# A change to a kernel

A Trainium2 kernel in raw Bass. Each change is traced through the code before it is run; then its result is given, and at the end why.

## The inputs

From the reference program:

~~~python
D_MODEL = 1024
BATCH = 1
SEQ = 256
DEPTH = 2
N_HEADS = 16
HEAD_DIM = D_MODEL // N_HEADS
ROPE_THETA = 10000.0
N_MIXERS = 2
DN_ALPHA = (2 * DEPTH) ** 0.25
DN_BETA = (8 * DEPTH) ** -0.25
LN_EPS = 1e-5
NEG = -1e30
FORCE = 1e9
NSA_KV_GROUPS = 4
NSA_HPG = N_HEADS // NSA_KV_GROUPS
NSA_KV_DIM = NSA_KV_GROUPS * HEAD_DIM
NSA_CMP_LEN = 32
NSA_CMP_STRIDE = 16
NSA_CMP_HIDDEN = 256
NSA_SEL_BLOCK = 64
NSA_SEL_TOPN = 16
NSA_WINDOW = 512
NSA_QB = 64
NSA_IN_DIM = D_MODEL + 6 * NSA_KV_DIM + 3 * N_HEADS
MOBA_BLOCK = 256
MOBA_TOPK = 3
MOBA_QB = 16
MOBA_IN_DIM = 3 * D_MODEL
N_EXPERTS = 16
N_GROUPS = 4
EXPERTS_PER_GROUP = N_EXPERTS // N_GROUPS
TOP_K = 2
D_EXPERT = 512
N_NSA_LAYERS = (DEPTH + 1) // 2
N_MOBA_LAYERS = DEPTH // 2
kernel_name = 'nsa_moba_interleaved_grouped_moe_deepnorm'
~~~

The reference program's inputs, by name, type and shape:

~~~text
x: float32 [1, 256, 1024]
nsa_w_in: float32 [1, 1024, 2608]
nsa_w_out: float32 [1, 1024, 1024]
nsa_cmp_k_w1: float32 [1, 2048, 256]
nsa_cmp_k_w2: float32 [1, 256, 64]
nsa_cmp_v_w1: float32 [1, 2048, 256]
nsa_cmp_v_w2: float32 [1, 256, 64]
nsa_cmp_k_pos: float32 [1, 32, 64]
nsa_cmp_v_pos: float32 [1, 32, 64]
moba_w_in: float32 [1, 1024, 3072]
moba_w_out: float32 [1, 1024, 1024]
router_w: float32 [1024, 16]
router_bias: float32 [16]
moe_w_gate: float32 [2, 16, 1024, 512]
moe_w_up: float32 [2, 16, 1024, 512]
moe_w_down: float32 [2, 16, 512, 1024]
ln_g: float32 [2, 2, 1024]
ln_b: float32 [2, 2, 1024]
~~~

## The kernel

This version passes the check below. Parts that the changes do not touch are left out, as marked.

~~~python
from collections import namedtuple
from contextlib import ExitStack
import numpy as np
import concourse.bass as bass
from concourse import mybir
F32 = mybir.dt.float32
F32R = mybir.dt.float32r
BF16 = mybir.dt.bfloat16
I32 = mybir.dt.int32
ALU = mybir.AluOpType
ACT = mybir.ActivationFunctionType
AX = mybir.AxisListType
P = 128
D, S = 1024, 256
T = S // P
KJ = D // P
H, DH = 16, 64
G, HPG = 4, 4
UNIT = 512
# ... lines 20 to 22 left out
CL, CS = 32, 16
NC = (S - CL) // CS + 1
CH = 256
E, EG = 16, 4
# ... lines 27 to 29 left out
SLOTS = 64
ROUNDS = S // SLOTS
WBUF = 3
SLOT = 8
DUOS = PAIRS // 2
CONST = {}
# ... lines 36 to 42 left out
def constants():
    c = np.zeros((P, NCONST), np.float32)
    def put(name, a):
        at, n = CONST[name]
# ... lines 47 to 67 left out
    put("ccos", np.tile(cos, (G, 1)))
    put("csin", np.tile(sin, (G, 1)))
    m = np.full((S, CS), NEG, f)
    m[:, 0:NC] = np.where(end[None, :] <= np.arange(S)[:, None], 0.0, NEG)
    put("cmask", tiles(m))
    put("side", (p[:, None] // CS % 2 == np.arange(2)[None, :]) * 1.0)
    put("valid", tiles((np.arange(S) >= CL - 1)[:, None] * 1.0))
    put("slot", np.broadcast_to(np.arange(SLOTS) + 1, (P, SLOTS)))
# ... lines 76 to 82 stand in the diff
            return ctx.enter_context(nc.sbuf_tensor(name, shape, dt))
        def sem(name):
            return ctx.enter_context(nc.semaphore(name))
        ring = sb("ring", [P, SLOT, KJ * UNIT])
        wh = sb("wh", [P, WBUF, UNIT], F32R)
        wl = sb("wl", [P, WBUF, UNIT], F32R)
        cst = sb("cst", [P, NCONST])
        X = sb("X", [P, T, D])
        xh = sb("xh", [P, KJ, S], F32R)
        xl = sb("xl", [P, KJ, S], F32R)
        R2 = sb("R2", [P, T * D])
        R3 = sb("R3", [P, T * D])
# ... lines 95 to 99 left out
        rw = sb("rw", [P, KJ, E])
# ... lines 101 to 103 left out
        over = sb("over", [1, 2], I32)
        ps = ctx.enter_context(nc.psum_tensor("ps", [P, 8, 512], F32))
        def const(name):
            at, n = CONST[name]
            return cst[:, at:at + n]
        ident = const("ident")
        used = [0]
        def tiny(n):
            used[0] += n
            assert used[0] <= 832
# ... lines 114 to 120 stand in the diff
        rope_b = [R6[:, (2 + n) * UNIT:(3 + n) * UNIT] for n in range(2)]
        Pb = [R5[:, n * 768:(n + 1) * 768] for n in range(3)]
        PTb = [R6[:, n * 768:(n + 1) * 768].rearrange("p (a k) -> p a k", a=2) for n in range(2)]
# ... lines 124 to 126 left out
        raw = R2[:, :].rearrange("p (a g u c) -> p a g u c", a=T, g=2 * G, u=2)
# ... lines 128 to 148 left out
        nmax = tiny(8).rearrange("p (b a h) -> p b a h", b=2, a=T)
        coef = tiny(12).rearrange("p (b t a) -> p b t a", b=3, t=T)
        bst = tiny(T * 12).rearrange("p (a h s) -> p a h s", a=T, h=2)
        mv = tiny(T * 2).rearrange("p (a s) -> p a s", a=T)
        ve = tiny(T)
        half = tiny(T)
        rstd = tiny(T)
        rb = tiny(E)
# ... lines 157 to 167 stand in the diff
        gate = tiny(T * E).rearrange("p (a e) -> p a e", a=T)
        slot_gate = tiny(1)
        cmax = tiny(T * H)
        csum = tiny(T * H)
        x_in, ident_in, c_in, s_in = sem("x_in"), sem("ident_in"), sem("c_in"), sem("s_in")
# ... lines 173 to 181 left out
        L = LS(*(sem(n) for n in LS._fields))
        base = [LS(*[0] * len(LS._fields)),
                LS(xt=4, xh=4, xt_sb=4, proj=11, rope_mul=8, roped=8, copied=7, tr=8, tr_copied=8, s_done=16, mx=16, exp=16,
                   coef=16, scaled=16, pt=16, pt_sb=32, pv=16, ot_sb=8, mix=4, ln_in=32)]
        kcvc_t, stat_done, gelu, hg_t, hgt_sb, w2_done, kc_rope, kc_add, kct, kct_sb, v_blocks = (
            sem(n) for n in "kcvc_t stat_done gelu hg_t hgt_sb w2_done kc_rope kc_add kct kct_sb v_blocks".split())
        c_scored, c_less, c_exp, c_scaled, c_t, c_t_sb = (sem(f"cmp_{n}") for n in "scored less exp scaled t t_sb".split())
        LN = namedtuple("LN", "stats rstd x_ready")
# ... lines 190 to 198 stand in the diff
        XD = namedtuple("XD", "w " + " ".join(RD._fields) + " shift")
        spare = [XD(*(sem(f"{n}_more{l}") for n in XD._fields)) for l in range(2)]
        NSA_COLS = [1024, 1536, 2048, 0, 512]
# ... lines 202 to 211 left out
        def places_of_stream():
            slots, before, line = [], [], [(None, n) for n in range(SLOT)]
# ... lines 214 to 233 left out
        def wait_consumed(eng, what):
# ... lines 235 to 240 left out
            elif n in OUT:
                l, w = divmod(OUT.index(n), 2)
                eng.wait_ge(L.mix, base[l].mix + T + w + 1)
# ... lines 244 to 269 left out
        def _(sp):
# ... lines 271 to 278 left out
            def slot_free(what):
                if BEFORE[AT[what]]:
                    wait_consumed(sp, BEFORE[AT[what]])
                elif SLOT_OF[AT[what]] == SLOT:
                    l = what[1] // (6 * PAIRS)
                    sp.wait_ge(L.mix, base[l].mix + 2 * T)
# ... lines 285 to 303 left out
            def load_expert(n):
# ... lines 305 to 308 left out
                if in_halves(what):
                    if k == 5:
                        for h in range(2):
                            for e in range(2):
                                to = ("moe", n - 1 + e)
                                c = slice(2 * D * h, 2 * D * (h + 1))
                                sp.dma_start(in_slot(to)[:, c], expert_src(l, 2 * i + e, 2)[:, c]).then_inc(landing(to, h)[0], 16)
                    return
                sp.dma_start(in_slot(what), expert_src(l, 2 * i + k % 2, k // 2)).then_inc(landing(what, 0)[0], 16)
            def load_ln(k, signal):
                l, s = k // 2, k % 2
                sp.dma_start(lnw[:, 0], ln_g[l, s:s + 1].to_broadcast([P, D])).then_inc(signal, 16)
                sp.dma_start(lnw[:, 1], ln_b[l, s:s + 1].to_broadcast([P, D])).then_inc(signal, 16)
            def spare_rounds(rd, l):
                with sp.Fori(0, ROUNDS - 1) as rho:
                    with sp.Fori(0, PAIRS) as i:
                        experts = [sp.snap(2 * i), sp.snap(2 * i + 1)]
                        sp.wait_ge(rd.gathered, sp.snap(2 * i + 2 * PAIRS * rho + 1))
                        for k in range(3):
                            for e in range(2):
                                sp.dma_start(ring[:, 2 * k + e], expert_src(l, experts[e], k)).then_inc(rd.w, 16)
                    sp.wait_ge(rd.comb, 2 * T * PAIRS * (rho + 1))
                    sp.sem_inc(round_over, 1)
            sp.dma_start(X[:, :, :], x.rearrange("(a p) c -> p a c", p=P)).then_inc(x_in, 16)
            sp.dma_start(cst[:, 0:P], consts[:, 0:P]).then_inc(ident_in, 16)
            load_unit(0)
            sp.dma_start(cst[:, P:], consts[:, P:]).then_inc(c_in, 16)
            for s, (w2_, pos_) in enumerate(((cmp_kw2, cmp_kpos), (cmp_vw2, cmp_vpos))):
                sp.dma_start(w2[:, s], w2_.rearrange("(k p) n -> p k n", p=P)).then_inc(s_in, 16)
# ... lines 338 to 343 stand in the diff
            load_cmp(0, cmp_kw1)
            load_cmp(1, cmp_vw1)
            for u in range(3, 7):
                load_unit(u)
            for l in range(2):
                B, C = base[l], rbase[l]
# ... lines 350 to 355 left out
                sp.wait_ge(L.pt, B.pt + len(ITEMS[l]))
# ... lines 357 to 359 left out
                sp.wait_ge(N.x_ready, ready(2 * l, T - 1, 1))
# ... lines 361 to 363 left out
                sp.wait_ge(R.over, C.over + 1)
                most = sp.value_load(over[0:1, 0:1], min_val=0, max_val=S)
                with sp.If(most > SLOTS):
                    sp.wait_ge(main.comb, 2 * T * PAIRS * (l + 1))
                    spare_rounds(spare[l], l)
            for a in range(T):
                sp.wait_ge(N.x_ready, ready(3, a, 1))
                sp.dma_start(out[a * P:(a + 1) * P, :], X[:, a]).then_inc(out_done, 16)
            sp.wait_ge(out_done, 16 * T)
        def bc(ap, axis, n):
            ap = ap.unsqueeze(axis)
            shape = list(ap.shape)
            shape[axis] = n
            return ap.to_broadcast(shape)
# ... lines 378 to 380 left out
        def _(pe):
            mm, tp = nc.tensor.matmul, nc.tensor.transpose
            def transpose_tile(a, signal, bank, wait):
                for w in range(2):
                    wait(w)
                    for jj in range(4):
                        j = 4 * w + jj
                        last = tp(ps[:, bank + w, jj * P:(jj + 1) * P], X[:, a, j * P:(j + 1) * P], ident)
                    last.then_inc(signal, 1)
            def project(l, i):
                B = base[l]
                n = 2 * i
                if n >= 4:
                    if ropes(l, n - 3):
                        pe.wait_ge(L.rope_mul, B.rope_mul + ropes(l, n - 3))
                    if copies(l, n - 3):
                        pe.wait_ge(L.copied, B.copied + copies(l, n - 3))
                for j in range(KJ):
                    c = chunk(U0[l] + i, j)
                    pe.wait_ge(w_lo, c + 1)
                    for a in range(T):
                        to, tok = ps[:, (n + a) % 4, :], slice(a * P, (a + 1) * P)
# ... lines 403 to 409 left out
            def transpose_roped(l, r):
                B = base[l]
# ... lines 412 to 421 left out
            def scores(l, m):
                B = base[l]
                jq, br, jk, _ = ITEMS[l][m]
                if m == 0:
                    pe.wait_ge(L.tr_copied, B.tr_copied + 8)
                    pe.wait_ge(L.copied, B.copied + copies(l, LAST[l] - 1))
# ... lines 428 to 434 left out
                for t in range(T):
                    at, n = t * P, (t + 1) * P
# ... lines 437 to 440 left out
            def transpose_probs(l, m):
                B = base[l]
# ... lines 443 to 445 left out
                for a in range(2):
                    for b in range(3):
                        at = 384 * a + b * P
                        last = tp(ps[:, 4 + a, b * P:(b + 1) * P], Pb[m % 3][:, at:at + P], ident)
                last.then_inc(L.pt, 1)
            def times_v(l, m):
                B = base[l]
# ... lines 453 to 473 left out
            def compressed_scores():
                pe.wait_ge(kct_sb, 1)
                pe.wait_ge(v_blocks, 1)
                for a in range(2):
                    mm(ps[:, 6 + a, 0:T * P], identb[:, :], bc(cmaskb[:, :, :], 2, H // 2), start=True, stop=False,
                       skip_group_check=True)
                for t in range(T):
                    for jq in range(H // 2):
                        for a in range(2):
                            h, g = slice(64 * a, 64 * a + 64), 2 * (jq // 4) + a
                            at = t * P + jq * CS
# ... lines 485 to 487 left out
            def compressed_probs_transposed():
                pe.wait_ge(c_scaled, 1)
                for u in range(2):
                    for t in range(T):
                        at = (t * 2 + u) * P
# ... lines 493 to 513 left out
            def mix_out(l, a, w, js):
                B, u = base[l], OUT[2 * l + w]
                for j in js:
                    if a == 0 and w == 0:
                        pe.wait_ge(L.ot_sb, B.ot_sb + j + 1)
                    if a == 0 and j % 4 == 0:
                        pe.wait_ge(*landing(("unit", u), j // 4))
                    last = mm(ps[:, 2 * a + w, :], OT[j][:, a * P:(a + 1) * P],
                              in_slot(("unit", u))[:, j * UNIT:(j + 1) * UNIT],
                              start=False, stop=(j == KJ - 1), skip_group_check=True)
                if j == KJ - 1:
                    last.then_inc(L.mix, 1)
# ... lines 526 to 546 stand in the diff
                    for k in range(2):
                        last = mm(ps[:, bank, at * n:(at + 1) * n], Xp[k][:, a, j, :],
                                  Pm[:, a].rearrange("p e c -> p (e c)")[:, 0:n],
                                  start=(at == 0 and a == 0 and k == 0), stop=(a == T - 1 and k == 1), skip_group_check=True)
                return last
            def gather(rd, bank, js, n):
                for at, j in enumerate(js):
# ... lines 554 to 559 left out
            def to_hidden(to, xe, at, slots, done, parts=()):
# ... lines 561 to 566 left out
                last.then_inc(done, 1)
# ... lines 568 to 575 left out
            def from_hidden(rd, slots, order, second=None):
                for n, (k, w) in enumerate(order):
                    if second and n == 4:
                        for to in second:
                            pe.wait_ge(*landing(to, 1))
                    for e in range(2):
                        at = (2 * k + w) * UNIT
# ... lines 583 to 594 left out
            def experts(l):
                rd = main
                pe.wait_ge(rd.onehot, DUOS * l + 1)
                for bank in range(4):
                    gather_tile(bank, (2 * bank, 2 * bank + 1), 4 * SLOTS, 1).then_inc(rd.gathered, 1)
                for i in range(PAIRS):
# ... lines 601 to 605 left out
                    for w, done in ((0, rd.gate_done), (1, rd.up_done)):
# ... lines 607 to 610 left out
                        to_hidden(w, XeT[i // 2 % 2], P * (i % 2), slots[2 * w:2 * w + 2], done,
                                  [((rd.xe, rd.xa)[p % 2], 2 * g + 1 + p // 2) for p in range(4)] if w == 0 and i % 2 == 0
                                  else ())
                        if w == 0:
                            pe.wait_ge(rd.gp, g + 1)
                            if i:
                                pe.wait_ge(rd.y_lo, 2 * n)
# ... lines 618 to 624 stand in the diff
                    transpose_hidden(rd)
                    if more:
                        pe.wait_ge(rd.onehot, g + 2)
                        gather(rd, 1, (2 * part, 2 * part + 1), 4 * SLOTS)
# ... lines 629 to 663 left out
            for l in range(2):
                B, C = base[l], rbase[l]
                for a in range(T):
                    transpose_tile(a, L.xt, 2 * a, (lambda w: pe.wait_ge(x_in, 16)) if l == 0 else
                                   (lambda w: pe.wait_ge(N.x_ready, ready(1, a, w))))
                pe.wait_ge(L.xt_sb, B.xt_sb + 4)
                project(l, 0)
                project(l, 1)
                if l == 0:
                    pe.wait_ge(L.copied, B.copied + 2)
# ... lines 674 to 704 left out
                    for a in range(T):
                        for j in range(KJ):
                            for k, (xs, ws) in enumerate(((xh, wh), (xh, wl), (xl, wh))):
                                cols = ws[:, GATES % WBUF, j * 3 * H:(j + 1) * 3 * H]
                                last = mm(ps[:, 10 % 4, a * 64:a * 64 + 3 * H], xs[:, j, a * P:(a + 1) * P], cols,
# ... lines 710 to 716 stand in the diff
                        for k in range(2):
                            last = mm(ps[:, 6, (1 + u) * DH:(2 + u) * DH], vcols[:, k, u],
                                      w2[:, 1, k, :], start=(k == 0), stop=(k == 1))
# ... lines 720 to 723 left out
                    tp(ps[:, 7, 256:320], kcr[0:64, :], ident[0:64, 0:64]).then_inc(kct, 1)
# ... lines 725 to 727 left out
                        transpose_roped(1, r + 1)
                        project(1, 2 + r // 2)
# ... lines 730 to 753 stand in the diff
                most = pe.value_load(over[0:1, 0:1], min_val=0, max_val=S)
                with pe.If(most > SLOTS):
                    with pe.Fori(0, ROUNDS - 1) as rho:
                        spare_round(spare[l], rho)
# ... lines 758 to 766 stand in the diff
                    act.wait_ge(*landing(("unit", u), j // 4))
                wait_buffer(act, c)
                copy(wh[:, c % WBUF], in_slot(("unit", u))[:, j * UNIT:(j + 1) * UNIT]).then_inc(w_hi, 1)
            def tr_copy(l, r):
                B = base[l]
                act.wait_ge(L.tr, B.tr + r + 1)
                a = r % 2
                if l == 0 and r < 4:
                    dst, n = kT[:, 2 * (r // 2):2 * (r // 2) + 2, a * P:(a + 1) * P], 2
                elif l == 0:
                    dst, n = qT[:, 4 * (r // 2 - 2):4 * (r // 2 - 1), a * P:(a + 1) * P], 4
                else:
                    d = qT if r < 4 else kT
                    dst, n = d[:, 4 * (r // 2 % 2):4 * (r // 2 % 2) + 4, a * P:(a + 1) * P], 4
                copy(dst, ps[:, 4 + r % 2, 0:n * P].rearrange("p (b t) -> p b t", b=n)).then_inc(L.tr_copied, 1)
            def copy_rows(rd, xe, bank, js, n):
                copy(xe[:, js.start:js.stop, 0:n], ps[:, bank, :].rearrange("p (j c) -> p j c", c=n)).then_inc(rd.xa, 1)
            def silu(rd):
                nc.scalar.activation(sg, ps[:, 0, :], ACT.Silu).then_inc(rd.silu, 1)
            def scale_y(rd, w):
                nc.scalar.activation(Yp[0][w], ps[:, 2 + w, :], ACT.Copy, scale=slot_gate).then_inc(rd.y_hi, 1)
# ... lines 788 to 817 left out
            for l in range(2):
                B, C = base[l], rbase[l]
                for n in range(4):
                    act.wait_ge(L.xt, B.xt + n + 1)
# ... lines 822 to 824 left out
                if l == 0:
                    for i in range(5):
                        for j in range(KJ):
                            split_hi(i, j)
                            if i == 1 and j in (1, 3):
                                n = j // 2
                                act.wait_ge(L.proj, B.proj + n + 1)
                                copy(raw[:, n], bc(ps[:, n, :].rearrange("p (g c) -> p g c", g=2 * G), 2, 2)).then_inc(L.copied, 1)
# ... lines 833 to 835 left out
                            if i in (2, 3) and j in (4, 7):
# ... lines 837 to 839 left out
                                c = 256 * (n // 2 - 1)
                                copy(V[0][:, n % 2, c:c + 256], ps[:, n % 4, 256:512]).then_inc(L.copied, 1)
# ... lines 842 to 848 stand in the diff
                    act.wait_ge(hg_t, 1)
                    copy(hgT, ps[:, 7, 0:2 * P].rearrange("p (k c) -> p k c", k=2)[:, :, 0:64]).then_inc(hgt_sb, 1)
                    for k in range(2):
                        copy(vcols[:, k].rearrange("p u (i c) -> p u i c", i=4),
                             bc(ps[:, 7, k * P + 64:(k + 1) * P].rearrange("p (u c) -> p u c", u=2), 2, 4)).then_inc(hgt_sb, 1)
                    act.wait_ge(L.proj, B.proj + 11)
                    nc.scalar.activation(gates, ps[:, 2, 0:128].rearrange("p (a h) -> p a h", a=T)[:, :, 0:3 * H],
                                         ACT.Sigmoid).then_inc(L.copied, 1)
# ... lines 857 to 859 left out
                    copy(kcT, ps[:, 7, 256:320]).then_inc(kct_sb, 1)
                else:
                    def values(c):
                        act.wait_ge(L.proj, B.proj + 9 + c)
                        copy(V[1][:, c % 2, (c // 2) * UNIT:(c // 2 + 1) * UNIT], ps[:, c % 4, :]).then_inc(L.copied, 1)
# ... lines 865 to 874 left out
                for m in range(n + 2):
                    if m < n:
# ... lines 877 to 879 left out
                        for t in range(T):
                            for a in range(2):
                                c, w = t * P, (t + 1) * P
                                to = Pb[m % 3][:, 384 * a + c:384 * a + c + w]
                                last = nc.scalar.activation(to, ps[:, 2 * (m % 2) + a, c:c + w], ACT.Exp,
# ... lines 885 to 888 left out
                        act.wait_ge(c_less, 1)
                        nc.scalar.activation(Pc, Pc, ACT.Exp).then_inc(c_exp, 1)
# ... lines 891 to 906 stand in the diff
                with act.If(most > SLOTS):
                    act.wait_ge(main.comb, 2 * T * PAIRS * (l + 1))
# ... lines 909 to 913 left out
        def _(pool):
            tt = nc.gpsimd.tensor_tensor
            steps = [0]
            def step(ins):
                steps[0] += 1
                ins.then_inc(pool_step, 1)
                pool.wait_ge(pool_step, steps[0])
            def weigh(rd, e0, n):
                return tt(GP[:, :, 0:n], Pm[:, :, 0:n], bc(gate[:, :, e0], 3, SLOTS), ALU.mult).then_inc(rd.gp, 1)
# ... lines 923 to 938 left out
            for l in range(2):
                B, C = base[l], rbase[l]
                for r in range(8):
                    pool.wait_ge(L.rope_mul, B.rope_mul + r + 1)
                    n = 256 if l == 0 and r < 4 else UNIT
                    tt(stage[r % 2][:, 0:n], stage[r % 2][:, 0:n], rope_b[r % 2][:, 0:n], ALU.add).then_inc(L.roped, 1)
                    if l == 0 and r == 7:
                        pool.wait_ge(kc_rope, 1)
                        n = 64
                        tt(kcr[0:n, :].rearrange("p (u c) -> p u c", u=2), bc(kca[0:n, :], 1, 2), bc(kcb[0:n, :], 1, 2),
                           ALU.add).then_inc(kc_add, 1)
                for m in range(len(ITEMS[l])):
# ... lines 951 to 954 left out
                    tt(p3[:, :, P:3 * P], p3[:, :, P:3 * P], bc(c[:, 1], 2, 2 * P), ALU.mult).then_inc(L.scaled, 1)
                for k in (2 * l, 2 * l + 1):
                    for t in range(T):
                        pool.wait_ge(N.stats, k * T + t + 1)
                        tt(rstd[:, t:t + 1], ve[:, t:t + 1], half[:, t:t + 1], ALU.pow).then_inc(N.rstd, 1)
                        if k == 2 * l:
                            for w in range(2):
                                c = slice(64 * w, 64 * w + 64)
                                pool.wait_ge(R.xp, C.xp + 2 * t + w + 1)
                                tt(Xp[1][:, t, :, c], X[:, t].rearrange("p (c j) -> p j c", j=KJ)[:, :, c],
                                   Xp[0][:, t, :, c], ALU.subtract).then_inc(R.xl, 1)
                    if k == 2 * l:
                        pool.wait_ge(R.table, C.table + 1)
                        experts(l)
                        pool.wait_ge(R.over, C.over + 1)
# ... lines 970 to 977 left out
        def _(dve):
            tt, ts, copy = nc.vector.tensor_tensor, nc.vector.tensor_scalar, nc.vector.tensor_copy
            stt = nc.vector.scalar_tensor_tensor
            steps = [0]
            def step(ins):
# ... lines 983 to 991 stand in the diff
                nc.vector.memset(causalb[:, P:2 * P], 0.0)
                copy(causalb[:, :].rearrange("p (b k) -> p b k", b=3)[:, 0:3:2], bc(const("causal"), 1, 2)).then_inc(bconst, 1)
                copy(cmaskb[:, :, :], const("cmask").rearrange("p (t k) -> p t k", t=T)).then_inc(bconst, 1)
            def split_x(l, a):
                for w in range(2):
# ... lines 997 to 999 left out
                    tt(xl[:, j, t], ps[:, n, :].rearrange("p (j t) -> p j t", j=4), xh[:, j, t], ALU.subtract).then_inc(L.xt_sb, 1)
            def split_lo(u, j):
                c = chunk(u, j)
# ... lines 1003 to 1009 stand in the diff
                    src = ps[h, 4 + 2 * w + gp, :].rearrange("p (g n m) -> p g n m", g=2, m=2 * 8)
                    for half_ in range(2):
                        s4 = src[:, :, half_:half_ + NC, par:16:2]
                        d4 = stat_kv[w][h, 8 * half_:8 * half_ + 8, 2 * gp:2 * gp + 2, 0:NC].rearrange("p m g n -> p g n m")
                        pp = bc(bc(posT[h, w, 8 * half_:8 * half_ + 8], 1, NC), 1, 2)
                        last = tt(d4, s4, pp, ALU.add)
                    last.then_inc(stat_done, 1)
            def rope(l, r):
                B = base[l]
# ... lines 1019 to 1027 left out
                src, to, to_b = ps[:, n % 4, 0:nh * DH], stage[r % 2][:, 0:nh * DH], rope_b[r % 2][:, 0:nh * DH]
                if l == 0 and nh == 8:
                    src = src.rearrange("p (a i c) -> p a i c", a=2, i=4)
                    to, to_b = (v.rearrange("p (i a c) -> p a i c", a=2, i=4) for v in (to, to_b))
                else:
                    src, to, to_b = (v.rearrange("p (h c) -> p h c", h=nh) for v in (src, to, to_b))
                rope_mul(src, to, to_b, cos, sin).then_inc(L.rope_mul, 1)
# ... lines 1035 to 1042 left out
            def attention_max(l, m):
                B = base[l]
# ... lines 1045 to 1057 left out
            def compressed_scale():
# ... lines 1059 to 1066 left out
                tt(p3, p3, bc(csum, 2, CS), ALU.mult).then_inc(c_scaled, 1)
            def compressed_copy():
                dve.wait_ge(c_t, 1)
                copy(PTc, ps[:, 7, :].rearrange("p (u t) -> p u t", u=2)).then_inc(c_t_sb, 1)
            def coefficients(l, m):
                B = base[l]
# ... lines 1073 to 1078 left out
                if l == 0:
                    step(last)
                    h0 = 8 * (jq // 4) + jq % 4
                    g = gates[:, :, br * H:(br + 1) * H].rearrange("p t (u i) -> p t u i", i=4)
                    last = tt(c, c, g[:, :, h0 // 4:h0 // 4 + 2, h0 % 4], ALU.mult)
                last.then_inc(L.coef, 1)
            def half_stats(t, w, bank, signal, n):
                dve.wait_ge(signal, n)
                return nc.vector.bn_stats(bst[:, t, w, :], ps[:, bank + w, :])
            def layer_norm(k, t, bank, ln_in, ln_n):
                step(nc.vector.bn_aggr(mv[:, t], bst[:, t].rearrange("p w s -> p (w s)")))
                ts(ve[:, t:t + 1], mv[:, t, 1:2], EPS, None, ALU.add).then_inc(N.stats, 1)
                dve.wait_ge(ln_in, ln_n)
                for w in range(2):
                    c = slice(w * UNIT, (w + 1) * UNIT)
                    last = stt(X[:, t, c], ps[:, bank + w, :], mv[:, t, 0:1], lnw[:, 0, c], ALU.subtract, ALU.mult)
                    if w == 0:
                        first = steps[0] = steps[0] + 1
                    else:
                        steps[0] += 1
                    last.then_inc(dve_step, 1)
                dve.wait_ge(N.rstd, k * T + t + 1)
                for w in range(2):
                    c = slice(w * UNIT, (w + 1) * UNIT)
                    dve.wait_ge(dve_step, first + w)
                    stt(X[:, t, c], X[:, t, c], rstd[:, t:t + 1], lnw[:, 1, c], ALU.mult, ALU.add).then_inc(N.x_ready, 1)
# ... lines 1105 to 1110 left out
            def choose(C, a):
                dve.wait_ge(R.score, C.score + a + 1)
# ... lines 1113 to 1117 left out
                step(stt(c3, r3, 1.5, b3, ALU.is_lt, ALU.mult))
                step(nc.vector.tensor_reduce(gs[:, 0:EG], c3, AX.X, ALU.add))
                ranks(gs[:, 0:EG].unsqueeze(1), 1, gsel[:, 0:EG].unsqueeze(1))
                stt(groups(sel[:, a]), bc(gsel[:, 0:EG], 2, EG), 0.5, s3, ALU.is_lt, ALU.mult).then_inc(R.sel, 1)
            def gate_values(C, a):
                dve.wait_ge(R.sel, C.sel + a + 1)
                w = ch[:, 0:E]
                step(tt(w, sc[:, a], sel[:, a], ALU.mult))
# ... lines 1126 to 1134 stand in the diff
                return tt(Pm[:, :, 0:n], bc(bc(const("slot"), 1, n), 1, T), bc(pos[:, :, e0], 3, SLOTS), ALU.is_equal
                          ).then_inc(rd.onehot, 1)
            def copy_rows(rd, xe, bank, js, n):
                copy(xe[:, js.start:js.stop, 0:n], ps[:, bank, :].rearrange("p (j c) -> p j c", c=n)).then_inc(rd.xe, 1)
            def hidden(rd):
                by_row = lambda v: v.rearrange("p (c k) -> p k c", k=FJ)
                tt(hid.rearrange("p (k c) -> p k c", k=FJ), by_row(sg), by_row(ps[:, 1, :]), ALU.mult).then_inc(rd.h, 1)
            def copy_hidden(rd):
                copy(hT, ps[:, 0, :].rearrange("p (k c) -> p k c", k=FJ)).then_inc(rd.ht_sb, 1)
            def slot_tables(rd, b):
                gt = ps[:, 3, 0:T * P]
                ts(PmT[:, b], gt.rearrange("p (a c) -> p a c", a=T), 0.0, None, ALU.is_gt)
                nc.vector.tensor_reduce(slot_gate, gt, AX.X, ALU.add).then_inc(rd.gsum, 1)
            def rest_y(rd, w):
                stt(Yp[1][w], ps[:, 2 + w, :], slot_gate, Yp[0][w], ALU.mult, ALU.subtract).then_inc(rd.y_lo, 1)
# ... lines 1150 to 1175 left out
            def spare_round(rd, rho):
                ts(pos, pos, float(-SLOTS), None, ALU.add).then_inc(rd.shift, 1)
# ... lines 1178 to 1193 left out
            for l in range(2):
                B, C = base[l], rbase[l]
                if l == 0:
# ... lines 1197 to 1208 left out
                    tt(wl[:, GATES % WBUF, 0:KJ * 3 * H], wgt[:, :, :].rearrange("p j c -> p (j c)"),
                       wh[:, GATES % WBUF, 0:KJ * 3 * H], ALU.subtract).then_inc(w_lo, 1)
# ... lines 1211 to 1220 left out
                    dve.wait_ge(L.copied, 7)
                    for t in range(T):
                        last = ts(gates[:, t, 0:H], gates[:, t, 0:H], const("valid")[:, t:t + 1], None, ALU.mult)
                    step(last)
                else:
                    for i in range(6):
                        for j in range(KJ):
# ... lines 1228 to 1233 stand in the diff
                        attention_max(l, m)
                    if 1 <= m <= n:
# ... lines 1236 to 1238 left out
                    if 2 <= m < n + 2:
                        dve.wait_ge(L.pt, B.pt + m - 1)
                        copy(PTb[m % 2][:, 0, :], ps[:, 4, 0:3 * P]).then_inc(L.pt_sb, 1)
                    if l == 0 and m == 2:
                        compressed_scale()
                    if l == 0 and m == 3:
                        compressed_copy()
                    if m >= 4 and (m - 4) % nb == nb - 1:
                        dve.wait_ge(L.pv, B.pv + m - 3)
                        jq = (m - 4) // nb
                        copy(OT[jq], ps[:, 6 + jq % 2, 0:S]).then_inc(L.ot_sb, 1)
# ... lines 1250 to 1269 stand in the diff
                    dve.wait_ge(main.comb, 2 * T * PAIRS * (l + 1))
                    with dve.Fori(0, ROUNDS - 1) as rho:
# ... lines 1272 to 1275 left out
                half_stats(0, 0, 4, main.comb, n + 1)
                half_stats(1, 0, 6, main.comb, n + 2)
# ... lines 1278 to 1284 left out
def kernel(**inputs):
# ... lines 1286 to 1288 left out
    places = lambda p: np.ascontiguousarray(p[0].reshape(CL // 2, 2 * DH).T)
    beside = lambda w: w.reshape(2, 2, 4, DH, D).transpose(0, 2, 1, 3, 4).reshape(D, D)
    arrays = {
# ... lines 1292 to 1294 left out
        "cmp_kpos": places(a["nsa_cmp_k_pos"]), "cmp_vpos": places(a["nsa_cmp_v_pos"]),
        "w_in1": a["moba_w_in"][0], "w_out1": a["moba_w_out"][0],
# ... lines 1297 to 1302 stand in the diff
    for name, v in arrays.items():
        v = np.ascontiguousarray(v)
# ... lines 1305 to 1310 left out
~~~

## The check

Each version is built for the chip and then run in the instruction-level simulator with its race detector on. The run must end, and the outputs must be finite and agree with the reference within bounds. A version can fail by a data race, a semaphore race, a deadlock, NaN or inf, wrong values, a read of memory that it has not written, or a refusal by the build. The simulator fills memory that was never written with NaN and refuses most reads of bytes that still belong to an earlier tile. The race detector takes semaphore waits and drains, with what follows from them, as order. Queue order serves between TensorE's matmuls and transposes, except in the row-tile case below; on another engine it does not order a compute instruction's write after an earlier compute instruction's read, whatever the distance. It also counts as data races, when nothing orders them, two engines on one PSUM bank and 32-partition quadrant, reads included; two matmuls from different row tiles of one tiling mode into one bank and quadrant; and two Pool instructions in which different Q7 cores both read or both write the same 16 partitions, the cores being counted from each operand's start partition. A wait on an engine's compute instruction covers its earlier compute instructions. Most reads of SBUF or PSUM bytes last written under another tensor's name are refused, padding included.

## Change 1, to the kernel above

~~~diff
--- before.py
+++ after.py
@@ -76,7 +76,7 @@
     put("lower", np.broadcast_to(np.where(np.arange(EG)[None, :] < np.arange(EG)[:, None], -1.2e-38, 0.0), (P, EG, EG)))
     return c
 def build(nc, x, consts, w_in0, w_out0, cmp_kw1, cmp_kw2, cmp_vw1, cmp_vw2, cmp_kpos, cmp_vpos,
-          w_in1, w_out1, router_w, router_b, w_gate, w_up, w_down, ln_g, ln_b, out):
+          w_in1, w_out1, router_w, router_b, w_gate, w_up, w_down, ln_g, ln_b, ln_cols, out):
     ctx = ExitStack()
     with ctx:
         def sb(name, shape, dt=F32):
@@ -114,7 +114,8 @@
             return small[:, used[0] - n:used[0]]
         qT = R2[:, :].rearrange("p (j t) -> p j t", j=KJ)
         OT = [R6[:, 1536 + j * S:1536 + (j + 1) * S] for j in range(6)] + [R5[:, 2304 + j * S:2304 + (j + 1) * S] for j in range(2)]
-        xTr = R3[:, :].rearrange("p (j t) -> p j t", j=KJ)
+        Y = R2[:, :].rearrange("p (a c) -> p a c", a=T)
+        yT = R3[:, :].rearrange("p (j t) -> p j t", j=KJ)
         Xp = [v[:, :, :].rearrange("p j t -> p (j t)").rearrange("p (a j c) -> p a j c", a=T, j=KJ) for v in (xh, xl)]
         XeT = [v[:, :].rearrange("p (j c) -> p j c", j=KJ) for v in (R2, R3)]
         stage = [R6[:, n * UNIT:(n + 1) * UNIT] for n in range(2)]
@@ -157,11 +158,14 @@
         sc = tiny(T * E).rearrange("p (a e) -> p a e", a=T)
         bs = tiny(T * E).rearrange("p (a e) -> p a e", a=T)
         cg = tiny(T * E * EG)
-        ch = tiny(T * E * EG)
+        ch = tiny(E)
         rank = tiny(T * E)
-        sel2 = tiny(T * E)
-        gs = tiny(T * EG)
-        gsel = tiny(T * EG)
+        sel2 = tiny(E)
+        gs = tiny(EG)
+        gsel = tiny(EG)
+        lncol = tiny(4 * KJ).rearrange("p (l w j) -> p l w j", l=2, w=2)
+        grw = tiny(KJ * E).rearrange("p (j e) -> p j e", j=KJ)
+        folded = tiny(2 * E)
         sel = tiny(T * E).rearrange("p (a e) -> p a e", a=T)
         wsum = tiny(T)
         pos = tiny(T * E).rearrange("p (a e) -> p a e", a=T)
@@ -190,9 +194,9 @@
         N = LN(*(sem(f"ln_{n}") for n in LN._fields))
         def ready(k, t, w):
             return 2 * (k * T + t) + w + 1
-        RT = namedtuple("RT", "xt xt_sb logits score sel pos hot table over xp xl ln_in")
+        RT = namedtuple("RT", "y_sb grw xt xt_sb logits fixed score sel pos hot table over xp xl ln_in")
         R = RT(*(sem(f"route_{n}") for n in RT._fields))
-        rbase = [RT(*[0] * len(RT._fields)), RT(xt=4, xt_sb=4, logits=T, score=T, sel=T, pos=T, hot=1, table=1, over=1,
+        rbase = [RT(*[0] * len(RT._fields)), RT(y_sb=4, grw=1, xt=4, xt_sb=4, logits=T, fixed=T, score=T, sel=T, pos=T, hot=1, table=1, over=1,
                                                xp=2 * T, xl=2 * T, ln_in=32)]
         RD = namedtuple("RD", "gate_done up_done gathered onehot gp silu h xe xa gt gsum ht ht_sb y0 y y_hi y_lo comb")
         main = RD(*(sem(f"{n}_main") for n in RD._fields))
@@ -338,6 +342,7 @@
                 sp.dma_start(posT[:, s], pos_).then_inc(s_in, 16)
             sp.dma_start(wgt[:, :, :], w_in0[:, 2560:2608].rearrange("(j p) n -> p j n", p=P)).then_inc(s_in, 16)
             sp.dma_start(rw[:, :, :], router_w.rearrange("(j p) n -> p j n", p=P)).then_inc(s_in, 16)
+            sp.dma_start(lncol, ln_cols.rearrange("p (l w j) -> p l w j", l=2, w=2)).then_inc(s_in, 16)
             sp.dma_start(rb, router_b.to_broadcast([P, E])).then_inc(s_in, 16)
             load_unit(1)
             load_unit(2)
@@ -526,21 +531,34 @@
             def seed(bank, a, w, stop):
                 mm(ps[:, bank, :], const("alphai"), X[:, a, w * UNIT:(w + 1) * UNIT],
                    start=True, stop=stop, skip_group_check=True)
-            def logits(l, a):
-                pe.wait_ge(R.xt_sb, rbase[l].xt_sb + 2 * a + 2)
-                for j in range(KJ):
-                    last = mm(ps[:, 7 * a, 0:E], xTr[:, j, a * P:(a + 1) * P], rw[:, j, :],
-                              start=(j == 0), stop=(j == KJ - 1))
-                last.then_inc(R.logits, 1)
+            def transpose_y(l, a, w):
+                n = 2 * a + w
+                pe.wait_ge(R.y_sb, rbase[l].y_sb + n + 1)
+                for jj in range(4):
+                    last = tp(ps[:, 4 + n, jj * P:(jj + 1) * P], Y[:, a, (4 * w + jj) * P:(4 * w + jj + 1) * P], ident)
+                last.then_inc(R.xt, 1)
+            def logits(l, a, w):
+                pe.wait_ge(R.xt_sb, rbase[l].xt_sb + (2 if a == 0 else 3 + w))
+                if a == 0 and w == 0:
+                    pe.wait_ge(R.grw, rbase[l].grw + 1)
+                for j in range(4 * w, 4 * w + 4):
+                    last = mm(ps[:, 4 + a, 0:E], yT[:, j, a * P:(a + 1) * P], grw[:, j, :],
+                              start=(j == 0), stop=(j == KJ - 1), skip_group_check=True)
+                if a == 0 and w == 1:
+                    last = mm(ps[:, 4, E:3 * E], const("ones"), rank, start=False, stop=True, skip_group_check=True)
+                if w:
+                    last.then_inc(R.logits, 1)
             def count_before(a):
                 before, ones = const("before"), const("ones")
+                to = ps[:, 4 + a, 3 * E:4 * E]
+                last = mm(to, before, sel[:, a], start=False, stop=(a == 0), skip_group_check=True)
                 if a == 0:
-                    mm(ps[:, 1, 0:E], before, sel[:, 0], start=True, stop=True).then_inc(R.pos, 1)
+                    last.then_inc(R.pos, 1)
                     return
-                mm(ps[:, 7, E:2 * E], before, sel[:, 1], start=True, stop=False)
-                mm(ps[:, 7, E:2 * E], ones, sel[:, 0], start=False, stop=True)
+                mm(to, ones, sel[:, 0], start=False, stop=True, skip_group_check=True)
                 for b in range(T):
-                    last = mm(ps[0:1, 7, 2 * E:3 * E], ones[:, 0:1], sel[:, b], start=(b == 0), stop=(b == T - 1))
+                    last = mm(ps[0:1, 5, 4 * E:5 * E], ones[:, 0:1], sel[:, b], start=False, stop=(b == T - 1),
+                              skip_group_check=True)
                 last.then_inc(R.pos, 1)
             def gather_tile(bank, js, n, a):
                 for at, j in enumerate(js):
@@ -618,7 +636,7 @@
                             transpose_gates(rd, 2 * (i % 2))
                     if i == 0:
                         pe.wait_ge(R.over, rbase[l].over + 1)
-                        seed(7, 1, 1, True)
+                        seed(5, 0, 1, True)
                     if i:
                         combine(rd, (i - 1) % 2, (2 * n - 1, 2 * n), range(2) if more else (0,))
                     pe.wait_ge(rd.h, n + 1)
@@ -710,7 +728,7 @@
                                           start=(j == 0 and k == 0), stop=(j == KJ - 1 and k == 2))
                     last.then_inc(L.proj, 1)
                     pe.wait_ge(hgt_sb, 3)
-                    pe.wait_ge(s_in, 112)
+                    pe.wait_ge(s_in, 128)
                     for k in range(2):
                         mm(ps[0:64, 6, 0:DH], hgT[:, k, 0:64], w2[:, 0, k, :], start=(k == 0), stop=(k == 1))
                     for u in range(2):
@@ -730,24 +748,34 @@
                 attention(l)
                 mix_out(l, 0, 0, range(6, KJ))
                 mix_out(l, 0, 1, range(KJ))
-                mix_out(l, 1, 0, range(KJ))
-                transpose_tile(0, R.xt, 4, lambda w: pe.wait_ge(N.x_ready, ready(2 * l, 0, w)))
+                transpose_y(l, 0, 0)
+                mix_out(l, 1, 0, range(0, 4))
+                transpose_y(l, 0, 1)
+                mix_out(l, 1, 0, range(4, KJ))
+                for w in range(2):
+                    logits(l, 0, w)
                 mix_out(l, 1, 1, range(0, 4))
-                logits(l, 0)
-                mix_out(l, 1, 1, range(4, KJ))
+                transpose_y(l, 1, 0)
+                mix_out(l, 1, 1, range(4, 6))
                 pe.wait_ge(R.sel, C.sel + 1)
                 count_before(0)
-                for w in range(2):
-                    seed(4 + w, 0, w, True)
-                transpose_tile(1, R.xt, 6, lambda w: pe.wait_ge(N.x_ready, ready(2 * l, 1, w)))
-                logits(l, 1)
+                mix_out(l, 1, 1, range(6, KJ))
+                logits(l, 1, 0)
                 pe.wait_ge(R.hot, C.hot + 1)
                 pe.wait_ge(R.xl, C.xl + 2)
-                for bank in range(4):
+                gather_tile(0, (0, 1), 4 * SLOTS, 0)
+                transpose_y(l, 1, 1)
+                gather_tile(1, (2, 3), 4 * SLOTS, 0)
+                logits(l, 1, 1)
+                pe.wait_ge(N.x_ready, ready(2 * l, 1, 0))
+                for bank in (2, 3):
                     gather_tile(bank, (2 * bank, 2 * bank + 1), 4 * SLOTS, 0)
+                seed(4, 0, 0, True)
                 seed(6, 1, 0, True)
                 pe.wait_ge(R.sel, C.sel + 2)
                 count_before(1)
+                pe.wait_ge(N.x_ready, ready(2 * l, 1, 1))
+                seed(7, 1, 1, True)
                 pe.wait_ge(R.xl, C.xl + 2 * T)
                 experts(l)
                 pe.wait_ge(R.over, C.over + 1)
@@ -758,9 +786,6 @@
         @block.scalar
         def _(act):
             copy = nc.scalar.copy
-            def transposed(dst, a, signal, at, done):
-                act.wait_ge(signal, at + 2 * a + 1)
-                copy(dst[:, 0:4, a * P:(a + 1) * P], ps[:, 4 + 2 * a, :].rearrange("p (j t) -> p j t", j=4)).then_inc(done, 1)
             def split_hi(u, j):
                 c = chunk(u, j)
                 if j % 4 == 0:
@@ -842,7 +867,7 @@
                             if i in (3, 4) and j in (1, 2):
                                 tr_copy(0, 2 * (i - 3) + j - 1)
                     wait_buffer(act, GATES)
-                    act.wait_ge(s_in, 112)
+                    act.wait_ge(s_in, 128)
                     copy(wh[:, GATES % WBUF, 0:KJ * 3 * H], wgt[:, :, :].rearrange("p j c -> p (j c)")).then_inc(w_hi, 1)
                     tr_copy(0, 4)
                     tr_copy(0, 5)
@@ -891,16 +916,35 @@
                     if m >= 2:
                         act.wait_ge(L.pt, B.pt + m - 1)
                         copy(PTb[m % 2][:, 1, :], ps[:, 5, 0:3 * P]).then_inc(L.pt_sb, 1)
+                def rows_copy(a, w):
+                    act.wait_ge(L.mix, B.mix + 2 * a + w + 1)
+                    copy(Y[:, a, w * UNIT:(w + 1) * UNIT], ps[:, 2 * a + w, :]).then_inc(R.y_sb, 1)
+                def rows_transposed(a, w):
+                    n = 2 * a + w
+                    act.wait_ge(R.xt, C.xt + n + 1)
+                    copy(yT[:, 4 * w:4 * w + 4, a * P:(a + 1) * P], ps[:, 4 + n, :].rearrange("p (j t) -> p j t", j=4)
+                         ).then_inc(R.xt_sb, 1)
                 def rows_hi(a, w):
                     c = slice(64 * w, 64 * w + 64)
                     act.wait_ge(N.x_ready, ready(2 * l, a, w))
                     copy(Xp[0][:, a, :, c], X[:, a].rearrange("p (c j) -> p j c", j=KJ)[:, :, c]).then_inc(R.xp, 1)
-                for a in range(T):
-                    rows_hi(a, 0)
-                    transposed(xTr, a, R.xt, C.xt, R.xt_sb)
-                    rows_hi(a, 1)
-                    act.wait_ge(R.logits, C.logits + a + 1)
-                    nc.scalar.activation(sc[:, a], ps[:, 7 * a, 0:E], ACT.Sigmoid).then_inc(R.score, 1)
+                def score(a):
+                    act.wait_ge(R.fixed, C.fixed + a + 1)
+                    nc.scalar.activation(sc[:, a], bs[:, a], ACT.Sigmoid, scale=-1.0).then_inc(R.score, 1)
+                rows_copy(0, 0)
+                rows_copy(0, 1)
+                rows_transposed(0, 0)
+                rows_transposed(0, 1)
+                rows_hi(0, 0)
+                rows_hi(0, 1)
+                rows_copy(1, 0)
+                score(0)
+                rows_transposed(1, 0)
+                rows_copy(1, 1)
+                rows_transposed(1, 1)
+                rows_hi(1, 0)
+                score(1)
+                rows_hi(1, 1)
                 experts(l)
                 act.wait_ge(R.over, C.over + 1)
                 most = act.value_load(over[0:1, 0:1], min_val=0, max_val=S)
@@ -983,9 +1027,6 @@
                 steps[0] += 1
                 ins.then_inc(dve_step, 1)
                 dve.wait_ge(dve_step, steps[0])
-            def transposed(dst, a, signal, at, done):
-                dve.wait_ge(signal, at + 2 * a + 2)
-                copy(dst[:, 4:8, a * P:(a + 1) * P], ps[:, 5 + 2 * a, :].rearrange("p (j t) -> p j t", j=4)).then_inc(done, 1)
             def mask_copies():
                 dve.wait_ge(c_in, 16)
                 copy(identb[:, :], ident).then_inc(bconst, 1)
@@ -1003,7 +1044,7 @@
                 dve.wait_ge(w_hi, c + 1)
                 tt(wl[:, c % WBUF], in_slot(("unit", u))[:, j * UNIT:(j + 1) * UNIT], wh[:, c % WBUF], ALU.subtract).then_inc(w_lo, 1)
             def windows(w, gp):
-                dve.wait_ge(s_in, 112)
+                dve.wait_ge(s_in, 128)
                 dve.wait_ge(kcvc_t, 2 * w + gp + 1)
                 for par in range(2):
                     h = slice(64 * par, 64 * par + 64)
@@ -1126,9 +1167,24 @@
                 step(nc.vector.tensor_reduce(wsum[:, a:a + 1], w, AX.X, ALU.add))
                 step(nc.vector.reciprocal(wsum[:, a:a + 1], wsum[:, a:a + 1]))
                 return ts(gate[:, a], w, wsum[:, a:a + 1], None, ALU.mult)
+            def fold_weights(l):
+                dve.wait_ge(s_in, 128)
+                step(tt(grw, rw[:, :, :], bc(lncol[:, l, 0], 2, E), ALU.mult))
+                bw = cg[:, 0:KJ * E].rearrange("p (j e) -> p j e", j=KJ)
+                step(tt(bw, rw[:, :, :], bc(lncol[:, l, 1], 2, E), ALU.mult))
+                nc.vector.tensor_reduce(rank[:, 0:E], grw.rearrange("p j e -> p e j"), AX.X, ALU.add)
+                nc.vector.tensor_reduce(rank[:, E:2 * E], bw.rearrange("p j e -> p e j"), AX.X, ALU.add).then_inc(R.grw, 1)
+            def fix_logits(l, a):
+                C = rbase[l]
+                dve.wait_ge(R.logits, C.logits + a + 1)
+                if a == 0:
+                    step(copy(folded, ps[:, 4, E:3 * E]))
+                dve.wait_ge(N.rstd, 2 * l * T + a + 1)
+                step(stt(bs[:, a], folded[:, 0:E], mv[:, a, 0:1], ps[:, 4 + a, 0:E], ALU.mult, ALU.subtract))
+                stt(bs[:, a], bs[:, a], rstd[:, a:a + 1], folded[:, E:2 * E], ALU.mult, ALU.subtract).then_inc(R.fixed, 1)
             def places(C, a):
                 dve.wait_ge(R.pos, C.pos + a + 1)
-                step(stt(pos[:, a], ps[:, 1, 0:E] if a == 0 else ps[:, 7, E:2 * E], 1.0, sel[:, a], ALU.add, ALU.mult))
+                step(stt(pos[:, a], ps[:, 4 + a, 3 * E:4 * E], 1.0, sel[:, a], ALU.add, ALU.mult))
             def one_hot_tile(a):
                 return tt(Pm[:, a, 0:4], bc(const("slot"), 1, 4), bc(pos[:, a, 0:4], 2, SLOTS), ALU.is_equal)
             def one_hot(rd, e0, n):
@@ -1228,6 +1284,7 @@
                             split_lo(7 + i, j)
                             if 1 <= i <= 4 and j in (2, 5):
                                 rope(1, 2 * (i - 1) + j // 5)
+                fold_weights(l)
                 n, nb = len(ITEMS[l]), BRANCHES[l]
                 for m in range(n + 4):
                     if m < n:
@@ -1250,20 +1307,20 @@
                 half_stats(0, 0, 0, L.mix, B.mix + 1)
                 step(half_stats(0, 1, 0, L.mix, B.mix + 2))
                 layer_norm(2 * l, 0, 0, L.ln_in, B.ln_in + 32)
-                transposed(xTr, 0, R.xt, C.xt, R.xt_sb)
                 half_stats(1, 0, 2, L.mix, B.mix + 3)
+                fix_logits(l, 0)
                 choose(C, 0)
+                places(C, 0)
+                one_hot_tile(0).then_inc(R.hot, 1)
+                step(gate_values(C, 0))
                 step(half_stats(1, 1, 2, L.mix, B.mix + 4))
                 layer_norm(2 * l, 1, 2, L.ln_in, B.ln_in + 32)
-                places(C, 0)
-                one_hot_tile(0).then_inc(R.hot, 1)
-                transposed(xTr, 1, R.xt, C.xt, R.xt_sb)
-                step(gate_values(C, 0))
+                fix_logits(l, 1)
                 choose(C, 1)
                 gate_values(C, 1).then_inc(R.table, 1)
                 places(C, 1)
                 one_hot_tile(1).then_inc(main.onehot, 1)
-                nc.vector.tensor_reduce(over[0:1, 0:1], ps[0:1, 7, 2 * E:3 * E], AX.X, ALU.max).then_inc(R.over, 1)
+                nc.vector.tensor_reduce(over[0:1, 0:1], ps[0:1, 5, 4 * E:5 * E], AX.X, ALU.max).then_inc(R.over, 1)
                 experts(l)
                 most = dve.value_load(over[0:1, 0:1], min_val=0, max_val=S)
                 with dve.If(most > SLOTS):
@@ -1297,6 +1354,7 @@
         "router_w": a["router_w"], "router_b": a["router_bias"].reshape(1, E),
         "w_gate": a["moe_w_gate"], "w_up": a["moe_w_up"], "w_down": a["moe_w_down"],
         "ln_g": a["ln_g"], "ln_b": a["ln_b"],
+        "ln_cols": np.stack([a["ln_g"][:, 0], a["ln_b"][:, 0]], 1).reshape(2, 2, KJ, P).transpose(3, 0, 1, 2).reshape(P, 4 * KJ),
     }
     nc = bacc.Bacc("TRN2", target_bir_lowering=False, num_devices=1, dynamic_dma_scratch_size=1024)
     feed, args = {}, []
~~~

### Trace

1. The diff, hunk by hunk.
 - `build` gains `ln_cols`, and `arrays` gains `"ln_cols"` in the same place, after `ln_b`.
 - `Y` is a view of R2 (also `qT`, `raw`, `XeT[0]`); `yT` replaces `xTr` on R3.
 - `tiny` regions: ch, sel2, gs, gsel shrink; lncol, grw, folded are new.
 - RT gains `y_sb`, `grw`, `fixed`; rbase[1] gets 4, 1, T.
 - SP: one more DMA on `s_in`; three waits go from 112 to 128.
 - PE: `transpose_y` (banks 4 to 7), `logits` by halves (banks 4, 5), `count_before` in the same banks; seed(7,1,1) moves earlier and seed(5,0,1) takes its place in `experts`.
 - PE main order: mix_out, transposes, logits, gathers and seeds are interleaved anew.
 - ACT: `rows_copy` reads banks 0 to 3, `rows_transposed` banks 4 to 7, `score` reads SBUF `bs`.
 - DVE: `transposed` goes; `fold_weights` and `fix_logits` arrive; places and `over` read banks 4 and 5.

2. Inputs and `s_in`. The printed waits needed 112 = 7·16; the added lncol DMA makes 8·16 = 128, and all three printed waits follow. `fold_weights` waits for 128 before reading lncol and rw. `ln_cols` is stacked (l, w, D), reshaped to (2, 2, KJ, P) and moved to P first, giving [128, 32]. The slice `lncol[:, l, 0]` is [P, 8], matching `rw` as "(j p)". These agree.

3. Tiny space. Removed: 112 + 16 + 4 + 4 = 136 floats. Added: 32 + 128 + 32 = 192. Net +56 floats against `assert used[0] <= 832`. Some `tiny` calls are in omitted lines, so the total cannot be formed and no refusal follows. The shrunken sizes fit the printed uses (`ch[:, 0:E]`, `gs[:, 0:EG]`); `ranks` is only partly visible.

4. Algebra. With raw row y, mean m and r = rstd, the logit is r·(y·gW) − r·m·sum(gW) + sum(bW). `fix_logits` forms m·sum(gW) − y·gW, times r, minus sum(bW): the negated logit. `scale=-1.0` in Sigmoid undoes the sign. The ones matmul over `rank` broadcasts both column sums into bank 4 columns 16 to 47. The values are right if the omitted ranking uses only later contents of `rank`.

5. PSUM bits in bank 4. `logits(0,0)` at j=0 has start=True, which clears the bank; columns 16:48 and 48:64 later use start=False, find clear bits and overwrite. Bank 5: j=0 of `logits(l,1,0)` clears, then 48:64 gets two accumulated matmuls and 64:80 two more, on partition 0. The Trainium skill's PSUM page says clear bits overwrite and set bits add, and the columns are disjoint, though a write sets a column over a whole quadrant: 64:80 is its own column range. This holds.

6. Banks 4 to 7 between engines. Does logits overwrite transposes still being copied? `logits(0,0)` waits xt_sb + 2, so ACT has finished banks 4 and 5. `logits(1,0)` waits + 3, `logits(1,1)` waits + 4. count_before(0) writes bank 4 after R.sel + 1, which DVE signals after `fix_logits(0)`. seed(4,0,0) comes after `ready(2l,1,0)`, signalled by DVE after `places(C, 0)`. seed(6,1,0) follows xt_sb + 4. seed(5,0,1) waits for R.over, the last read of bank 5. All closed by these waits.

7. R2 and R3. `rows_copy(0,0)` writes R2 after L.mix + 1; PE's qT reads precede mix_out, and a wait on PE's instruction covers its earlier ones. `transpose_y` waits y_sb + n + 1. XeT writes come after `gathered`, behind every transpose_y in PE order. Covered.

8. Banks 0 to 3: the new ACT reader. ACT runs `act.wait_ge(L.mix, B.mix + 2 * a + w + 1)` and then copies `ps[:, 2 * a + w, :]`. For a=0, w=0, l=0 this is L.mix ≥ 1, bank 0. DVE runs `half_stats(0, 0, 0, L.mix, B.mix + 1)`, that is `dve.wait_ge(signal, n)` and `bn_stats(bst[:, t, w, :], ps[:, bank + w, :])`: L.mix ≥ 1, bank 0. Both cover all 128 partitions. Does anything order the two reads?

9. Search for an edge. After `rows_copy(0,0)` ACT increments R.y_sb; the printed waiter is PE in `transpose_y`. DVE's path to `half_stats(0,0)` waits on L.pt, L.pv and L.mix, none of which follows y_sb. In the other direction, ACT's wait before `rows_copy(0,0)` is L.mix alone, and `half_stats(0,0)` carries no increment. Earlier order through PE brings both engines to the same L.mix event and orders neither against the other. The pair is unordered.

10. More of the same. `rows_copy(0,1)` waits L.mix + 2 and reads bank 1; `half_stats(0,1,0)` waits + 2 on bank 1. `rows_copy(1,0)` and `half_stats(1,0,2)` share bank 2 after + 3; the second halves share bank 3 after + 4. `layer_norm(…,0,0,…)` reads banks 0 and 1 again, also without a wait on y_sb. The PSUM page states that a ScalarE read and a VectorE read of one bank and quadrant raise the collision error, reads against reads included; the check counts that too. The surrounding printed code separates such reads, for example PTb halves on bank 4 for DVE and bank 5 for ACT.

11. Gathers onto banks 0 to 3. PE's `gather_tile(0…)` follows R.hot, which DVE signals after layer_norm 0, and follows the y_sb waits; banks 2 and 3 wait for `ready(2l,1,0)`, after both bank reads have been issued in layer_norm's first loop, and its `stt` waits there on dve_step. No second fault appears.

12. Waits for deadlock. ACT's `score(0)` needs R.fixed + 1, which needs R.logits + 1, which needs xt_sb + 2, issued before it. DVE's `choose(C,0)` needs R.score, then PE count_before(0) needs R.sel, with L.mix + 4 after it; DVE needs + 4 only after gate_values. No cycle is seen.

13. Weighing: the same-bank ACT and DVE reads after one L.mix value are unordered on every schedule and come in layer 0, before any value could be compared. The forecast is a data race on PSUM bank 0, with banks 1 to 3 alike.

Verdict before the run: it fails with a data race (chance of passing: 5 in 100).

### Result

The version failed with a data race.

~~~text
PsumBankConflict: PSUM bank conflict (core 0): Activation READ(ps) and the earlier DVE READ(ps) both use PSUM bank 0, partitions 0-31, and nothing orders them: the earlier instruction is DVE instruction #197 and engine Activation is only synchronized with DVE instructions through #196.
Prior Instruction I-5316 : DVE BNStats wait:S[mix]>=1 out=[dt.float32@small_set+160:[[832, 128], [1, 6]]] in=[dt.float32@ps_set:[[4096, 128], [1, 512]]] 
Current Instruction I-4175 : ACT TensorCopy wait:S[mix]>=1 out=[dt.float32@R2_set:[[2048, 128], [1, 512]]] in=[dt.float32@ps_set:[[4096, 128], [1, 512]]]  update:S[route_y_sb]++1
~~~

## Trying a fix

Steps 8 to 10 found this fault: DVE instruction #197, `BNStats`, is `half_stats(0, 0, ...)`, and the ACT `TensorCopy` is `rows_copy(0, 0)`. Both wait only for S[mix]>=1 on bank 0; ACT knows DVE through #196. All four statistics reads should follow `R.y_sb`.

~~~diff
--- before.py
+++ after.py
@@ -1305,8 +1305,8 @@
                         jq = (m - 4) // nb
                         copy(OT[jq], ps[:, 6 + jq % 2, 0:S]).then_inc(L.ot_sb, 1)
-                half_stats(0, 0, 0, L.mix, B.mix + 1)
-                step(half_stats(0, 1, 0, L.mix, B.mix + 2))
+                half_stats(0, 0, 0, R.y_sb, C.y_sb + 1)
+                step(half_stats(0, 1, 0, R.y_sb, C.y_sb + 2))
                 layer_norm(2 * l, 0, 0, L.ln_in, B.ln_in + 32)
-                half_stats(1, 0, 2, L.mix, B.mix + 3)
+                half_stats(1, 0, 2, R.y_sb, C.y_sb + 3)
                 fix_logits(l, 0)
                 choose(C, 0)
@@ -1314,5 +1314,5 @@
                 one_hot_tile(0).then_inc(R.hot, 1)
                 step(gate_values(C, 0))
-                step(half_stats(1, 1, 2, L.mix, B.mix + 4))
+                step(half_stats(1, 1, 2, R.y_sb, C.y_sb + 4))
                 layer_norm(2 * l, 1, 2, L.ln_in, B.ln_in + 32)
                 fix_logits(l, 1)
~~~

Each `R.y_sb` increment follows its ACT copy, which itself waited for `L.mix`, so DVE reads after both PE and ACT. The later `stt` reads follow too. The new waits close no printed cycle: `rows_copy(1, 0)` needs only the first layer norm, and `rows_copy(1, 1)` needs `R.fixed` and the third transpose, both ahead of the fourth wait. Remaining risks are a hidden second race, the PSUM bits and the altered routing rounding. Chance of passing: 77 in 100.

The patched version passed the check.

The pass confirms the forecast: with all four `half_stats` waits on `R.y_sb`, DVE reads banks 0 to 3 after ACT, a cure; it was not run on a chip. It gives up overlap: the bank 2 statistics now wait behind ACT's `rows_hi(0, 1)`. The forecast's "needs only the first layer norm" is false: `rows_copy(1, 0)` also waits for `B.mix + 2 * a + w + 1`, the third mix. The hunks were not tested singly.

## Why change 1 failed

The deciding rule stands in the Trainium skill's PSUM page and in the check: two engines on one bank and quadrant collide, reads included. Before the change ACT did not read the `mix_out` results in banks 0 to 3: its Sigmoid read bank 0 only after `logits(l, 0)` had written there, which came after the first tile's layer norm. That page measured ScalarE-read with VectorE-read raising `PSUM_COLLISION` and returning mostly wrong data when the accesses overlap, so a run on a chip can go wrong too.

The trace in hindsight. The trace's forecast was right, and steps 8 and 9 decided it. Step 11 holds but is loose in "there": the `stt` that signals `ready(2l,1,0)` waits on `dve_step` in the second loop, behind both first-loop reads on DVE, and a wait on it covers them. Step 6's waits hold. Step 10's other pairs, banks 1 to 3 and the `stt` reads, are not run as separate failures; the repair orders each of them, the `stt` reads because both halves' statistics now come after ACT's copies. Step 3's total and step 4's ranking rested on left-out lines; the patched version keeps those lines, which settles both for the check. Its pass also settles step 12's deadlock question, with the new waits in place.

To carry over. When a change gives an engine a read or a write of a PSUM bank and 32-partition quadrant that another engine also reads or writes, look for what orders the two accesses; a wait by both for the same semaphore value does not. Check the other engine's later accesses to that bank and quadrant in the same way.
